# A change to a kernel

A Trainium2 kernel in raw Bass. Each change is traced through the code before it is run; then its result is given, and at the end why.

## The inputs

From the reference program:

~~~python
D_MODEL = 1024
BATCH = 1
SEQ = 512
DEPTH = 1
CHUNK = 64
N_MEM = 256
MIX_WIDTH = D_MODEL
M_WIDTH = MIX_WIDTH // 2
M_HEADS = 4
M_HDIM = M_WIDTH // M_HEADS
M_CONV = 4
F_BIAS_LO = 3.0
F_BIAS_HI = 6.0
R_WIDTH = MIX_WIDTH - M_WIDTH
R_HDIM = 64
R_HEADS = R_WIDTH // R_HDIM
R_DECAY_LORA = 64
R_AAA_LORA = 64
R_GATE_LORA = 160
DECAY_SCALE = math.exp(-0.5)
X_HEADS = 4
X_HDIM = D_MODEL // X_HEADS
D_FF = 2816
FFN_CONV = 3
NORM_EPS = 1e-6
GN_EPS = 64e-5
M_COLS = 4 * M_WIDTH + 2 * M_HEADS
R_COLS = 3 * R_WIDTH + R_DECAY_LORA + R_AAA_LORA + R_GATE_LORA
IN_COLS = M_COLS + R_COLS
MEM_LEN = 256
ROPE_THETA = 500000.0
EPS = 1e-6
NEG = -1e30
Q_BLOCK = 128
N_BRANCH = 3
BRANCH_WIDTH = 512
A_HEADS = 8
A_HEAD_DIM = 64
A_ROT = A_HEAD_DIM // 4
IDX_HEADS = 8
IDX_DIM = 64
IDX_ROT = IDX_DIM // 4
TOPK_MAX = 256
B_HEADS = 8
B_NOPE = 64
B_ROPE = 32
B_VDIM = 64
B_QK = B_NOPE + B_ROPE
B_Q_RANK = 384
B_KV_RANK = 256
M_HEAD_DIM = 128
_drawn_inputs = setup_inputs
def setup_inputs(seed=0):
    out = dict(first_inputs(seed))
    for name, value in second_inputs(seed + 1).items():
        if name != "x":
            out[name + "_2"] = value
    return out
def setup_inputs(seed=0):
    import zlib
    import numpy as np
    out = dict(_drawn_inputs(seed))
    spreads = {}
    factors = {'norm_mix': 2.811,
     'm_conv_b': 7.819,
     'm_norm_g': 6.73,
     'r_a0': 3.293,
     'r_kk': 8.0,
     'r_gn_g': 7.506,
     'r_gn_b': 6.72,
     'norm_x': 8.0,
     'norm_mem': 8.0,
     'norm_ffn': 3.866,
     'f_conv_b': 5.644,
     'norm_final': 2.756,
     'g_norm_2': 7.951,
     'g_qn_a_2': 8.0,
     'g_kn_a_2': 8.0,
     'g_cq_2': 8.0,
     'g_ckv_2': 8.0,
     'g_qn_b_2': 8.0,
     'g_kn_b_2': 8.0,
     'g_mem_2': 8.0,
     'g_qn_m_2': 8.0,
     'g_kn_m_2': 8.0}
    for name, (base, spread) in spreads.items():
        noise = np.random.default_rng([zlib.crc32(name.encode()), seed]).standard_normal(out[name].shape)
        drawn = base * np.exp(spread * noise) if base else spread * noise
        out[name] = __import__('jax').numpy.asarray(drawn.astype(out[name].dtype))
    for name, factor in factors.items():
        out[name] = (out[name] * factor).astype(out[name].dtype)
    return out
~~~

## The kernel

This version passes the check below. Parts that the changes do not touch are left out, as marked.

~~~python
import math
from contextlib import ExitStack, contextmanager
import numpy as np
import concourse.bass as bass
from concourse import mybir
F32 = mybir.dt.float32
F32R = mybir.dt.float32r
I32 = mybir.dt.int32
ALU = mybir.AluOpType
ACT = mybir.ActivationFunctionType
AX = mybir.AxisListType.X
P = 128
S = 512
D = 1024
DT = D // P
ST = S // P
# ... lines 17 to 21 left out
MW, MH, MHD = 512, 4, 128
RW, RH, RHD = 512, 8, 64
CH = 64
# ... lines 25 to 31 stand in the diff
DFF = 2816
FT = DFF // P
M_COLS = 4 * MW + 2 * MH
TOPK = 128
AH, AHD, AROT = 8, 64, 16
BH, BNOPE, BROPE, BV, BQK = 8, 64, 32, 64, 96
# ... lines 38 to 44 left out
SLOT = 1024
# ... lines 46 to 50 left out
def padded(blocks, before=0):
    width = before + sum(b[4] for b in blocks)
    return ([(None, 0, 0, 0, before)] if before else []) + blocks + ([(None, 0, 0, 0, P - width)] if width < P else [])
def weight_plan():
    plan = []
# ... lines 56 to 88 left out
            plan.append(("branch", feature_tile("w_branch_2", m * P, P, BW, n * BW)))
# ... lines 90 to 193 left out
    def ge(self, n):
        return self.sem, self.base + n
    def all(self):
        return self.sem, self.base + self.total
class Kernel:
# ... lines 199 to 205 stand in the diff
        return self.counters[name]
    @contextmanager
    def stage(self):
        with self.nc.Block() as block:
            yield block
        for s in self.counters.values():
            s.base += s.total
            s.total = 0
    def sbuf(self, ctx, name, shape, dt=F32):
        return ctx.enter_context(self.nc.sbuf_tensor(name, shape, dt))
# ... lines 216 to 226 left out
    def prefetch(self, sp, used_at_end):
        if used_at_end > self.used_before:
            self.used_before, self.split_at_end = used_at_end, used_at_end + LEAD
        while self.loaded < min(len(self.plan), self.split_at_end + SLOTS):
# ... lines 231 to 234 left out
            sp.dma_start(self.ring[:, t % SLOTS, 0:w], self.weights[t, :, 0:w]).then_inc(self.landed[t % SLOTS], 16)
# ... lines 236 to 254 left out
    def load_small(self, sp, dst, src):
        sp.dma_start(dst, src).then_inc(self.small_landed, 16)
        self.small += 16
# ... lines 258 to 279 left out
def feature_major(x, ktiles=DT, n=S):
    def emit(k, pe, t0, bank, arriving=None):
        for kt in range(ktiles):
# ... lines 283 to 285 left out
            if arriving:
                pe.wait_ge(*arriving.ready(kt))
# ... lines 288 to 291 left out
                last.then_inc(k.tile_used, 1)
    return emit
# ... lines 294 to 300 stand in the diff
        count[job.engine] += 1
        nth.append(count[job.engine])
        slots.append((k.used, k.used + job.tiles))
        k.used += job.tiles
    with k.stage() as block:
        @block.sync
        def _(sp):
            if before:
                before(sp)
            k.prefetch(sp, k.used)
            if after:
                after(sp)
        @block.tensor
        def _(pe):
            if arriving:
                arriving.pe(pe)
            for i, (job, (t0, t1)) in enumerate(zip(jobs, slots)):
                assert all(k.plan[t][0] == job.name for t in range(t0, t1))
                if beside and i == beside_at[1]:
                    pe.wait_ge(*taken[jobs[beside.nt - 1].engine].ge(nth[beside.nt - 1]))
                    beside.pe_sums(pe)
                if beside and i == beside_at[2]:
                    if i > 4:
                        pe.wait_ge(*taken[jobs[4].engine].ge(nth[4]))
# ... lines 325 to 327 left out
                if i >= banks:
                    pe.wait_ge(*taken[jobs[i - banks].engine].ge(nth[i - banks]))
                job.emit(k, pe, t0, k.banks[i % banks], None if i else arriving)
        def take_out(eng, name):
            chain = Chain(eng, k.counter(f"{name}_step"))
            for i, (job, (t0, t1)) in enumerate(zip(jobs, slots)):
# ... lines 334 to 337 left out
                if job.engine == name:
                    eng.wait_ge(k.tile_used, t1)
                    job.take(eng, chain, k.banks[i % banks]).then_inc(*taken[name].inc())
                for j in ([i - 1] if i else []) + ([i] if i == len(jobs) - 1 else []):
                    if name == "act" and jobs[j].then:
                        eng.wait_ge(*taken[jobs[j].engine].ge(nth[j]))
                        jobs[j].then(eng)
        @block.scalar
        def _(act):
            if arriving:
# ... lines 348 to 353 stand in the diff
            if arriving:
                arriving.dve(dve)
            take_out(dve, "dve")
            if beside:
                beside.dve(dve)
        @block.gpsimd
        def _(pool):
            if arriving:
# ... lines 362 to 370 left out
class Background:
    def __init__(self, k, jobs):
        self.k, self.jobs, self.first = k, jobs, k.used
        self.pe_at = self.act_at = 0
        self.alone = len(jobs)
        self.taken = k.taken_in_background
# ... lines 377 to 379 left out
    def pe(self, pe, steps):
        k = self.k
        for at in range(self.pe_at, min(self.pe_at + steps, DT * len(self.jobs))):
            i, kt = divmod(at, DT)
            t = self.first + i
            if kt == 0:
                assert k.plan[t][0] == self.jobs[i][0]
                pe.wait_ge(*k.tile_ready(t))
                before = [j for j in range(i) if self.bank(j) == self.bank(i)]
                if before:
                    pe.wait_ge(k.background_taken, self.taken + before[-1] + 1)
# ... lines 391 to 397 left out
    def take(self, act, i):
        act.wait_ge(self.k.tile_used, self.first + i + 1)
        self.k.nc.scalar.copy(self.jobs[i][1], self.k.banks[self.bank(i)]).then_inc(self.k.background_taken, 1)
    def act(self, act, steps):
        for at in range(self.act_at, min(self.act_at + steps, DT * len(self.jobs))):
            i, kt = divmod(at, DT)
            if kt == 0:
                if i:
# ... lines 406 to 412 stand in the diff
            @block.tensor
            def _(pe):
# ... lines 415 to 422 stand in the diff
            @block.sync
            def _(sp):
                k.prefetch_split(sp)
class Idle:
    def pe(self, pe, steps):
        pass
    def act(self, act, steps):
        pass
# ... lines 431 to 438 left out
        def _(sp):
            if before:
                before(sp)
            k.prefetch(sp, k.used)
# ... lines 443 to 455 left out
        def _(act):
            k.split_high(act, first + n + LEAD)
            act.wait_ge(k.tile_used, first + n)
            for t in range(nt):
                take(act, t, k.banks[t][:, 0:width])
        @block.gpsimd
        def _(pool):
            k.split_low(pool, k.used + LEAD)
class Norms:
# ... lines 465 to 470 left out
        self.tiles = [(g, first, last) + tile for g, (size, members) in enumerate(groups)
                      for first, last, tile in [(m == 0, m == len(members) - 1, t) for m, t in enumerate(members)]]
# ... lines 473 to 495 left out
    def ready(self, i):
        G = self.named
        return G("norm_low").ge((i + 1) // 2) if i % 2 else G("low_dve").ge(i // 2 + 1)
    def all_ready(self, pe):
        for i in range(max(0, len(self.tiles) - 2), len(self.tiles)):
            pe.wait_ge(*self.ready(i))
    def act(self, act, beside=None):
        self.act_squares(act, beside)
        self.act_roots(act)
        if not self.k.split_h:
            self.k.split_high(act, 1)
        self.act_parts(act)
    def act_squares(self, act, beside=None):
        k, nc, G, n, nt, per, tiles = self.k, self.k.nc, self.named, self.n, self.nt, self.per, self.tiles
# ... lines 510 to 520 left out
        k, nc, G, n, nt, per, tiles = self.k, self.k.nc, self.named, self.n, self.nt, self.per, self.tiles
# ... lines 522 to 535 left out
        k, nc, G, n, nt, per, tiles = self.k, self.k.nc, self.named, self.n, self.nt, self.per, self.tiles
# ... lines 537 to 540 left out
    def pool(self, pool):
        self.pool_squares(pool)
        if not self.k.split_l:
            self.k.split_low(pool, 1)
        self.pool_parts(pool)
    def pool_squares(self, pool):
        k, nc, G, n, nt, per, tiles = self.k, self.k.nc, self.named, self.n, self.nt, self.per, self.tiles
# ... lines 548 to 556 left out
        k, nc, G, n, nt, per, tiles = self.k, self.k.nc, self.named, self.n, self.nt, self.per, self.tiles
# ... lines 558 to 563 left out
    def pe(self, pe):
        self.pe_sums(pe)
        self.pe_turns(pe)
    def pe_sums(self, pe):
        k, nc, G, n, nt, per, tiles = self.k, self.k.nc, self.named, self.n, self.nt, self.per, self.tiles
# ... lines 569 to 599 left out
        k, nc, G, n, nt, per, tiles = self.k, self.k.nc, self.named, self.n, self.nt, self.per, self.tiles
# ... lines 601 to 609 left out
    def dve(self, dve, beside=None):
        k, nc, G, n, nt, per, tiles = self.k, self.k.nc, self.named, self.n, self.nt, self.per, self.tiles
# ... lines 612 to 653 left out
        for g, (_, members) in enumerate(self.groups[self.plain:]):
            dve.wait_ge(*G("turned_ready").ge(g + 1))
            for m, (src, dst, rows, gain) in enumerate(members):
                if self.split and i >= self.N:
                    dve.wait_ge(*self.ready(i - self.N))
# ... lines 659 to 671 left out
            def _(sp):
                if beside:
                    beside.sp(sp)
                k.prefetch(sp, k.used)
            @block.scalar
            def _(act):
                norms.act(act, beside)
            @block.gpsimd
            def _(pool):
                norms.pool(pool)
            @block.tensor
            def _(pe):
                norms.pe(pe)
            @block.vector
            def _(dve):
                norms.dve(dve, beside)
# ... lines 688 to 692 left out
def conv(k, dve, chain, bank, dst, weights, bias, tile, taps):
# ... lines 694 to 696 left out
    for j in range(taps - 2, -1, -1):
        lag = taps - 1 - j
        ins = nc.vector.scalar_tensor_tensor(out=dst[:, lag:S], in0=bank[:, 0:S - lag], scalar=k.vec(f"{weights}{j}", tile),
                                             in1=dst[:, lag:S], op0=ALU.mult, op1=ALU.add)
        if j:
            chain(ins)
    return ins
# ... lines 704 to 724 stand in the diff
        for t in range(self.tiles):
            dve.wait_ge(*self.k.counter("silu_ready").ge(t + 1))
            self.k.nc.vector.tensor_tensor(self.z[:, t, :], self.y[:, t, :], self.z[:, t, :],
                                           ALU.mult).then_inc(*self.k.counter("gated_ready").inc())
        for t in range(self.tiles):
            dve.wait_ge(*self.k.counter("high_made").ge(t + 1))
            self.k.nc.vector.tensor_tensor(self.dst.lo[:, t, :], self.z[:, t, :], self.dst.hi[:, t, :].bitcast(F32),
                                           ALU.subtract).then_inc(*self.k.counter("low_made").inc())
class Splitting:
    def __init__(self, k, src, dst, tiles):
        self.k, self.src, self.dst, self.tiles = k, src, dst, tiles
    def ready(self, t):
        return self.k.counter("low_made").ge(t + 1)
    def all_ready(self, pe):
        pe.wait_ge(*self.ready(self.tiles - 1))
    def pe(self, pe):
        pass
    def act(self, act):
        for t in range(self.tiles):
            self.k.nc.scalar.copy(self.dst.hi[:, t, :], self.src[:, t, :]).then_inc(*self.k.counter("high_made").inc())
    def dve(self, dve):
        for t in range(self.tiles):
            dve.wait_ge(*self.k.counter("high_made").ge(t + 1))
            self.k.nc.vector.tensor_tensor(self.dst.lo[:, t, :], self.src[:, t, :], self.dst.hi[:, t, :].bitcast(F32),
                                           ALU.subtract).then_inc(*self.k.counter("low_made").inc())
    def pool(self, pool):
        pass
def mixer(k):
    nc = k.nc
    with ExitStack() as ctx:
        k.y = k.sbuf(ctx, "y", [P, DT, S])
        with ExitStack() as in_ctx:
# ... lines 757 to 760 left out
            lora = k.sbuf(in_ctx, "lora_w", [P, 4, RW])
            decay = k.sbuf(in_ctx, "decay", [P, PAIRS, NCH])
            first = Operands(k, 0, rkv, wd, ad, lora, decay, k.x[:, 0:4, :])
            with ExitStack() as m_ctx:
# ... lines 765 to 768 left out
                with ExitStack() as h_ctx:
                    h = halves(k, h_ctx, "h", [P, DT, S])
# ... lines 771 to 780 stand in the diff
    nc = k.nc
    def later_loads(sp):
        k.load_tables(sp)
        k.load_small(sp, lora[:], k.lora)
    project(k, [Job("m_qk", feature_major(h), "dve", lambda e, c, b, t=t: conv(k, e, c, b, qk[:, t, :], "m_conv_w", "m_conv_b", t, 4),
                    then=lambda act, t=t: nc.scalar.activation(qk[:, t, :], qk[:, t, :], ACT.Silu))
                for t in range(2 * MH)], normed, before=k.load_inputs, after=later_loads)
    with k.stage() as block:
        @block.vector
        def _(dve):
            c = VECTORS["mu_rkv"]
            nc.vector.tensor_scalar(k.keep_share[:], k.vecs[:, c:c + 16], -1.0, 1.0, ALU.mult, ALU.add)
# ... lines 793 to 797 left out
    jobs = [Job("m_o", feature_major(h), "act",
# ... lines 799 to 807 left out
    project(k, jobs, after=lambda sp: sp.wait_ge(*k.tables_landed))
def mlstm(k, qk, v, o, ipre, fpre, wd, gd, first):
    nc = k.nc
    y = k.y
    with ExitStack() as ctx:
# ... lines 813 to 871 left out
        G = k.counter
# ... lines 873 to 886 left out
        def weigh(dve, chain, h, j):
# ... lines 888 to 1008 left out
def rwkv(k, rkv, wd, ad, gd, lora, first):
    nc, G, y = k.nc, k.counter, k.y
    with ExitStack() as ctx:
# ... lines 1012 to 1015 left out
        with ExitStack() as pair_ctx:
            bufs = {n: k.sbuf(pair_ctx, n, [P, 2, ST, P]) for n in ("lbT", "lkT", "mbT", "mkT", "inv", "invT", "tmpU")}
            bufs["z"] = k.sbuf(pair_ctx, "zU", [P, 2, ST, CH])
            turned = k.sbuf(pair_ctx, "turned", [P, 4, ST, P])
# ... lines 1020 to 1031 stand in the diff
        self.k, self.p, self.wd, self.ad, self.lora, self.decay = k, p, wd, ad, lora, decay
        self.alpha, self.rho, self.beta, self.kappa = (values[:, i, :] for i in range(4))
        self.c, self.a, self.t1, self.t2 = (k.x[:, 4 + i, :] for i in range(4))
        self.r, self.kr, self.v = rkv[:, p, :], rkv[:, PAIRS + p, :], rkv[:, 2 * PAIRS + p, :]
    def pe(self, pe, step):
        k, nc, G, lora = self.k, self.k.nc, self.k.counter, self.lora
        w_cols = slice(self.p * P, (self.p + 1) * P)
        if step == 0:
# ... lines 1040 to 1042 left out
            nc.tensor.matmul(k.banks[6], lora[0:64, 1, w_cols], self.ad[:], start=True, stop=True).then_inc(*G("lora_ready").inc())
# ... lines 1044 to 1051 left out
        k, nc, G, p = self.k, self.k.nc, self.k.counter, self.p
# ... lines 1053 to 1067 left out
        k, nc, G, p = self.k, self.k.nc, self.k.counter, self.p
# ... lines 1069 to 1099 left out
def rwkv_units(k, p, own, following, bufs, turned, step_T, gain, query, decay):
    nc, G = k.nc, k.counter
    alpha, rho, beta, kappa, v = own.alpha, own.rho, own.beta, own.kappa, own.v
    ident = k.const("ident")
    lbT, lkT, mbT, mkT, inv, invT, tmp, z = (bufs[n] for n in ("lbT", "lkT", "mbT", "mkT", "inv", "invT", "tmpU", "z"))
# ... lines 1105 to 1126 left out
        def _(act):
            for i in range(4):
                act.wait_ge(*G("turned_ready").ge(i + 1))
                nc.scalar.copy(turned[:, i, :, :], bank[i]).then_inc(*G("turned_taken").inc())
# ... lines 1131 to 1147 left out
    with k.stage() as block:
# ... lines 1149 to 1202 left out
        def _(dve):
            for i, b in enumerate(levels):
                for e in range(2):
                    dve.wait_ge(*G("xcx_ready").ge(2 * i + e + 1))
                    nc.vector.tensor_tensor(inv[:, e], inv[:, e], bank[3 * e + 1], ALU.subtract)
                    nc.vector.tensor_tensor(invT[:, e], invT[:, e], bank[3 * e + 2], ALU.subtract).then_inc(*G("inverse_ready").inc())
                if following and i != 1:
                    following.dve(dve, (0, 2, 3, 4).index(i))
# ... lines 1211 to 1235 left out
        def _(act):
            for e in range(2):
                act.wait_ge(*G("wu_ready").ge(e + 1))
                nc.scalar.mul(wu[:, e], bank[e], -1.0).then_inc(*G("wu_taken").inc())
            act.wait_ge(*G("parts_ready").ge(1))
            nc.scalar.copy(k.y[:, 4 + p, :], k.banks[3])
        @block.vector
        def _(dve):
            dve.wait_ge(*G("parts_ready").ge(1))
            nc.vector.tensor_tensor(query[:, p, :], k.banks[2], rho, ALU.add)
            for q in range(2):
                step, new = (k.banks[b + 2 * q][:, 0:ST * CH].rearrange("p (c k) -> p c k", c=ST) for b in (4, 5))
                for e in range(2):
                    nc.vector.tensor_tensor(step_T[half[e], p, q::2], step[half[e]], over_units(ident[half[e], half[e]]), ALU.add)
                nc.vector.tensor_tensor(gain[:, p, q::2], new, decay[:, p, q::2].unsqueeze(2).to_broadcast([P, ST, CH]), ALU.mult)
def rwkv_recurrence(k, state, step_T, gain, query, decay):
    nc, G = k.nc, k.counter
# ... lines 1253 to 1256 left out
        def _(sp):
            sp.dma_start(k.x[:], k.xT).then_inc(k.small_landed, 16)
            k.small += 16
            sp.wait_ge(k.small_landed, k.small)
# ... lines 1261 to 1290 left out
    nc, G = k.nc, k.counter
# ... lines 1292 to 1306 left out
        def _(act):
            for p in range(PAIRS):
                act.wait_ge(*G("centred_ready").ge(p + 1))
                nc.scalar.activation(t[p], y[p], ACT.Square).then_inc(*G("square_ready").inc())
            for p in range(PAIRS):
                act.wait_ge(*G("var_ready").ge(p + 1))
                nc.scalar.activation(t[p], t[p], ACT.Sqrt).then_inc(*G("root_ready").inc())
# ... lines 1314 to 1343 left out
def attend(k, units, scale, background=Idle(), pace=0):
    nc, G = k.nc, k.counter
    n = len(units)
    scored, maxed, expd, scaled = G("score_ready"), G("max_ready"), G("exp_ready"), G("prob_ready")
    turned, copied, summed, taken = G("turned_ready"), G("turned_taken"), G("sum_ready"), G("out_taken")
# ... lines 1349 to 1443 left out
            def _(pool):
                k.split_low(pool, k.split_h)
            @block.sync
            def _(sp):
                k.prefetch_split(sp)
# ... lines 1449 to 1491 left out
def glu(k, h, arriving, gate, act_t):
    nc = k.nc
    conv_ready, silu_ready = k.counter("conv_ready"), k.counter("silu_ready")
    value_taken, high_made, low_made = k.counter("value_taken"), k.counter("high_made"), k.counter("low_made")
# ... lines 1496 to 1509 left out
    with k.stage() as block:
        @block.sync
        def _(sp):
            k.prefetch(sp, k.used)
        @block.tensor
        def _(pe):
            arriving.pe(pe)
            for f in range(FT):
                for half, taken in enumerate((conv_ready, value_taken)):
                    t = first + 2 * f + half
                    if f >= 4:
                        pe.wait_ge(*taken.ge(f - 3))
                    feature_major(h)(k, pe, t, k.banks[2 * (f % 4) + half], None if f or half else arriving)
        @block.vector
        def _(dve):
            arriving.dve(dve)
            chain = Chain(dve, k.counter("dve_step"))
            for f in range(FT):
                dve.wait_ge(k.tile_used, first + 2 * f + 1)
                if f >= GATES:
                    dve.wait_ge(*low_made.ge(f - GATES + 1))
# ... lines 1531 to 1547 left out
        def _(pool):
            arriving.pool(pool)
            for f in range(FT):
                k.split_low(pool, first + 2 * f + 2 + LEAD)
                if f:
                    low(pool, f - 1)
            low(pool, FT - 1)
class RopeTables:
    def __init__(self, k, ctx, freq, cos, sin, room):
        self.k, self.freq, self.cos, self.sin = k, freq, cos, sin
# ... lines 1558 to 1561 left out
    def dve(self, dve):
        k, nc, G, cos = self.k, self.k.nc, self.k.counter, self.cos
# ... lines 1564 to 1578 left out
        nc.vector.tensor_scalar(cos, cos, top, -top, ALU.min, ALU.max).then_inc(*G("angle_ready").inc())
        dve.wait_ge(*G("abs_ready").ge(1))
        nc.vector.tensor_scalar(cos, cos, -1.0, math.pi / 2, ALU.mult, ALU.add).then_inc(*G("cos_arg_ready").inc())
    def act(self, act):
        k, nc, G = self.k, self.k.nc, self.k.counter
        act.wait_ge(*G("angle_ready").ge(1))
        nc.scalar.activation(self.sin, self.cos, ACT.Sin)
        nc.scalar.activation(self.cos, self.cos, ACT.Abs).then_inc(*G("abs_ready").inc())
        act.wait_ge(*G("cos_arg_ready").ge(1))
        nc.scalar.activation(self.cos, self.cos, ACT.Sin)
def rotate_tiles(k, items, background, gained, gain, room):
    nc, G = k.nc, k.counter
# ... lines 1591 to 1594 left out
    with ExitStack() as ctx:
        tmp = k.sbuf(ctx, k.fresh("turned_half"), [P, 3, S])
        with k.stage() as block:
            @block.tensor
            def _(pe):
                pe.wait_ge(*G("gains_ready").ge(1))
                for i, (x, rows, matrix, cos, sin) in enumerate(items):
                    if i >= 4:
                        pe.wait_ge(*G("sin_taken").ge(i - 3))
                    nc.tensor.matmul(k.banks[i % 4][0:rows, :], matrix, x, start=True, stop=True).then_inc(*G("swapped").inc())
                    background.pe(pe, 1)
            @block.vector
            def _(dve):
                nc.vector.tensor_scalar(gained_matrix, plain_matrix, k.vec(gain, 0, all_rows), None, ALU.mult).then_inc(*G("gains_ready").inc())
                nc.vector.tensor_scalar(gained_cos, plain_cos, k.vec(gain, 0, all_rows), None, ALU.mult).then_inc(*G("gains_ready").inc())
                for i in range(len(items) + 1):
                    if i < len(items):
                        x, rows, matrix, cos, sin = items[i]
# ... lines 1613 to 1617 left out
                    if i:
                        x, rows, matrix, cos, sin = items[i - 1]
# ... lines 1620 to 1623 left out
            def _(act):
                background.act(act, len(items))
            @block.gpsimd
            def _(pool):
                pool.wait_ge(*G("gains_ready").ge(2))
                for i, (x, rows, matrix, cos, sin) in enumerate(items):
                    pool.wait_ge(*G("swapped").ge(i + 1))
                    nc.gpsimd.tensor_tensor(x, x, cos, ALU.mult).then_inc(*G("cos_ready").inc())
                k.split_low(pool, k.split_h)
            @block.sync
            def _(sp):
                k.prefetch_split(sp)
def choose_keys(k, qi, ki, wi, chosen, background):
    nc, G = k.nc, k.counter
    with ExitStack() as ctx:
        r = k.sbuf(ctx, "relu_dots", [P, 4, S])
        top = k.sbuf(ctx, "top8", [P, ST, 8])
        with k.stage() as block:
# ... lines 1642 to 1701 left out
            def _(pool):
                k.split_low(pool, k.split_h)
            @block.sync
            def _(sp):
# ... lines 1706 to 1712 stand in the diff
            dve.wait_ge(*k.counter("gate_ready").ge(m + 1))
            if n == 0:
                return nc.vector.tensor_tensor(merged[:, m, :], bank, sg[:, m, :], ALU.mult)
            chain(nc.vector.tensor_tensor(sg[:, m, :], bank, sg[:, m, :], ALU.mult))
            return nc.vector.tensor_tensor(merged[:, m, :], merged[:, m, :], sg[:, m, :], ALU.add)
# ... lines 1718 to 1725 stand in the diff
        y, z, sg = k.sbuf(ctx, "a_y", [P, 4, S]), k.sbuf(ctx, "a_z", [P, 4, S]), k.sbuf(ctx, "a_gate", [P, DT, S])
        with ExitStack() as at_ctx:
            qk = k.x
            v = k.sbuf(at_ctx, "a_v", [P, ST, AH * AHD])
            chosen = k.sbuf(at_ctx, "a_chosen", [P, ST, S])
            q_scale = k.sbuf(at_ctx, "a_q_scale", [P, ST, AH])
            with ExitStack() as index_ctx:
                qi = k.sbuf(index_ctx, "a_qi", [P, 4, S])
                ki = k.sbuf(index_ctx, "a_ki", [P, S])
                wi = k.sbuf(index_ctx, "a_wi", [P, ST, AH])
                wiT = k.sbuf(index_ctx, "a_wiT", [AH, S])
# ... lines 1737 to 1744 stand in the diff
                    return nc.scalar.copy(qk[:, 0, :], bank)
                jobs = [Job("a_qk", feature_major(k.h), "act", copy(qk[:, t, :]) if t else first_copy) for t in range(8)]
                jobs += [Job("a_qi", feature_major(k.h), "act", copy(qi[:, t, :])) for t in range(4)]
# ... lines 1748 to 1753 left out
                project(k, jobs, rms_norm(k, index_ctx, k.x, k.h, "g_norm_2", room=sg),
                        before=lambda sp: sp.dma_start(k.x_spill, k.x[:]).then_inc(k.spilled, 16))
# ... lines 1756 to 1758 left out
                    def _(pe):
                        for t in range(ST):
                            last = nc.tensor.matmul(k.banks[0][:, t * AH:(t + 1) * AH], wiT[:, t * P:(t + 1) * P],
                                                    k.const("ident", AH)[:, 0:AH], start=True, stop=True)
                        last.then_inc(*k.counter("turned_ready").inc())
                    @block.vector
                    def _(dve):
                        dve.wait_ge(*k.counter("turned_ready").ge(1))
                        nc.vector.tensor_copy(wi[:].rearrange("p t h -> p (t h)"), k.banks[0][:, 0:ST * AH])
                background = gates(k, "a_z", z, sg)
                head_norms(k, [(qk[:, t, :], P, 2, AHD, "g_qn_a_2" if t < 4 else "g_kn_a_2") for t in range(8)],
                           room=sg, kept=(4, q_scale[:], AHD ** -0.5))
                tiles = [qk[:, t, :] for t in range(8)] + [qi[:, t, :] for t in range(4)] + [ki[:]]
# ... lines 1772 to 1778 stand in the diff
                for t in range(ST):
                    keys, tok = (t + 1) * P, slice(t * P, (t + 1) * P)
                    units.append(Unit([(qk[rows, h // 2, tok], qk[rows, 4 + h // 2, 0:keys])], keys,
# ... lines 1782 to 1790 stand in the diff
        y, z, sg = k.sbuf(ctx, "b_y", [P, 4, S]), k.sbuf(ctx, "b_z", [P, 4, S]), k.sbuf(ctx, "b_gate", [P, DT, S])
        with ExitStack() as at_ctx:
# ... lines 1793 to 1795 left out
            rope = slice(BNOPE, BQK)
            q_scale = k.sbuf(at_ctx, "b_q_scale", [P, ST, BH])
            with ExitStack() as c_ctx:
                ch = halves(k, c_ctx, "b_c", [P, 5, S])
                c = q
                jobs = [Job("b_c", feature_major(k.h), "act", lambda e, cc, b, t=t: nc.scalar.copy(c[:, t, :], b)) for t in range(5)]
# ... lines 1802 to 1811 left out
                    def _(sp):
                        k.prefetch(sp, k.used)
# ... lines 1814 to 1824 left out
                    def _(act):
                        k.split_high(act, t + 1 + LEAD)
                        act.wait_ge(k.tile_used, t + 1)
                        for h in range(BH):
                            nc.scalar.copy(key[0:BNOPE, h, :], k.banks[h // 2][BNOPE * (h % 2):BNOPE * (h % 2) + BNOPE, :])
                    @block.gpsimd
                    def _(pool):
                        k.split_low(pool, k.used + LEAD)
                    @block.vector
                    def _(dve):
                        for h in range(BH):
                            nc.vector.tensor_copy(key[rope, h, :], k.rope_key)
                project_tokens(k, "b_uv", ch[:, 3:5, :], S, lambda act, t, b: nc.scalar.copy(v[:, t, :], b), ktiles=2)
            with ExitStack() as rope_ctx:
                cos, sin = k.sbuf(rope_ctx, "cos_b", [P, S]), k.sbuf(rope_ctx, "sin_b", [P, S])
                background = gates(k, "b_z", z, sg)
# ... lines 1841 to 1844 left out
                rotate_tiles(k, [(x[0:BQK, h, :], BQK, k.const("rotate_b", BQK), cos[0:BQK], sin[0:BQK])
                                 for x in (q, key) for h in range(BH)], background, BH, "g_qn_b_2", sg)
            units = []
            for h in range(BH):
                rows = slice(BV * (h % 2), BV * (h % 2) + BV)
                for t in range(ST):
                    keys, tok = (t + 1) * P, slice(t * P, (t + 1) * P)
                    units.append(Unit([(q[0:BQK, h, tok], key[0:BQK, h, 0:keys])], keys,
# ... lines 1853 to 1862 stand in the diff
        y, z, sg = k.sbuf(ctx, "m2_y", [P, 4, S]), k.sbuf(ctx, "m2_z", [P, 4, S]), k.sbuf(ctx, "m2_gate", [P, DT, S])
        with ExitStack() as at_ctx:
# ... lines 1865 to 1867 left out
            with ExitStack() as mem_ctx:
                mem, mem_norm = normed_memory(k, mem_ctx, k.memory_rows, "g_mem_2")
                project(k, [Job("m2_q", feature_major(k.h), "act",
                                lambda e, c, b, t=t: nc.scalar.copy(q[:, t, :], b)) for t in range(4)],
                        beside=mem_norm, beside_at=(0, 2, 3))
                project(k, [Job("m2_k", feature_major(mem, n=MEM), "act",
                                lambda e, c, b, t=t: nc.scalar.copy(key[:, t, :], b[:, 0:MEM])) for t in range(4)])
                project_tokens(k, "m2_v", mem, MEM, lambda act, t, b: nc.scalar.copy(value[:, t, :], b),
                               before=lambda sp: sp.dma_start(k.x[:], k.x_spill).then_inc(k.spilled, 16))
            background = gates(k, "m2_z", z, sg)
# ... lines 1878 to 1880 left out
            for h in range(4):
                for t in range(ST):
                    tok = slice(t * P, (t + 1) * P)
# ... lines 1884 to 1891 stand in the diff
        merged = k.sbuf(ctx, "merged", [P, DT, S])
        k.rope_key = k.const("chunk_start")[BNOPE:BQK, :]
# ... lines 1894 to 1902 stand in the diff
            for m in range(DT):
                sp.wait_ge(*k.counter("bank_taken_dve").ge(m + 1))
                sp.dma_start(k.out[:, m, :], k.x[:, m, :]).then_inc(k.stored, 16)
            sp.wait_ge(k.stored, 16 * DT)
        with k.stage() as block:
            @block.sync
# ... lines 1909 to 1918 stand in the diff
        k.x = k.sbuf(ctx, "x", [P, DT, S])
        k.parts = k.sbuf(ctx, "parts", [P, PARTS, 2, SLOT], F32R)
        psum = ctx.enter_context(nc.psum_tensor("banks", [P, 8, 512], F32))
        k.psum = psum
        k.banks = [psum[:, b, :] for b in range(8)]
# ... lines 1924 to 1926 left out
        k.spilled = ctx.enter_context(nc.semaphore("spilled"))
        k.x_spill = nc.dram_tensor("x_spill", (P, DT, S), F32, kind="Internal").ap()
        k.xT, k.split_h, k.split_l, k.used_before, k.split_at_end = xT, 0, 0, 0, 0
        k.tile_used = ctx.enter_context(nc.semaphore("tile_used"))
        x_landed = [ctx.enter_context(nc.semaphore(f"x_half{i}_landed")) for i in range(2)]
        tables_landed = ctx.enter_context(nc.semaphore("tables_landed"))
        k.background_taken, k.taken_in_background = ctx.enter_context(nc.semaphore("background_taken")), 0
        k.small_landed = ctx.enter_context(nc.semaphore("small_landed"))
        k.stored = ctx.enter_context(nc.semaphore("out_stored"))
        k.lora, k.memT, k.mem2T, k.positions = lora, memT, mem2T, positions
        def load_inputs(sp):
            for half, sem in enumerate(x_landed):
                part = slice(half * DT // 2, (half + 1) * DT // 2)
                sp.dma_start(k.x[:, part, :], xT[:, part, :]).then_inc(sem, 16)
                if half == 0:
                    sp.dma_start(k.consts[:, 0:2 * P], constants[:, 0:2 * P]).then_inc(tables_landed, 16)
                    sp.dma_start(k.vecs[:], vectors).then_inc(tables_landed, 16)
        def load_tables(sp):
            sp.dma_start(k.consts[:, 2 * P:], constants[:, 2 * P:]).then_inc(tables_landed, 16)
# ... lines 1946 to 1971 stand in the diff
    weights = np.zeros((len(plan), P, SLOT), np.float32)
    mats = {n: np.asarray(inputs[n][0]) for n in ("w_in", "w_out", "x_wq", "x_wkv", "x_wo", "f_up", "f_down",
                                      "w_in_2", "w_uq_2", "w_ukv_2", "w_mem_kv_2", "w_branch_2", "w_out_2")}
    mats["w_branch_2"] = mats["w_branch_2"].reshape(-1, D)
    for t, (_, blocks) in enumerate(plan):
# ... lines 1977 to 1983 left out
    lora = np.zeros((P, 4, RW), np.float32)
    lora[:64, 0], lora[:64, 1] = inputs["r_w_up"][0], inputs["r_a_up"][0]
    lora[:, 2], lora[:LORA_G - P, 3] = inputs["r_g_up"][0, :P], inputs["r_g_up"][0, P:]
    vectors = vector_table(inputs)
    constants, const_at = constant_table()
    arrays = {
        "weights": weights, "vectors": vectors, "constants": constants, "xT": tiles(inputs["x"][0]),
        "memT": tiles(inputs["mem"][0]), "mem2T": tiles(inputs["mem_2"][0]), "lora": lora,
        "positions": np.ascontiguousarray(inputs["positions_2"]),
    }
# ... lines 1994 to 2000 stand in the diff
~~~

## The check

Each version is built for the chip and then run in the instruction-level simulator with its race detector on. The run must end, and the outputs must be finite and agree with the reference within bounds. A version can fail by a data race, a semaphore race, a deadlock, NaN or inf, wrong values, a read of memory that it has not written, or a refusal by the build. The simulator fills memory that was never written with NaN and refuses most reads of bytes that still belong to an earlier tile.

## Change 1, to the kernel above

~~~diff
--- before.py
+++ after.py
@@ -25,7 +25,7 @@
 NCH = S // CH
 PAIRS = RW // P
 LORA_G = 160
-CHOOSE_STEPS = 56
+CHOOSE_STEPS = 64
 GATES = 4
 DECAY = math.exp(-0.5)
 XH, XHD = 4, 256
@@ -199,7 +199,6 @@
     def __init__(self, nc, ctx):
         self.nc, self.ctx, self.counters, self.names = nc, ctx, {}, 0
         self.small = 0
-        self.dumped = False
     def counter(self, name):
         if name not in self.counters:
             self.counters[name] = Counter(self.ctx.enter_context(self.nc.semaphore(name)))
@@ -294,7 +293,7 @@
 class Job:
     def __init__(self, name, emit, engine, take, tiles=1, then=None):
         self.name, self.emit, self.engine, self.take, self.tiles, self.then = name, emit, engine, take, tiles, then
-def project(k, jobs, arriving=None, before=None, after=None, banks=8, beside=None, beside_at=None):
+def project(k, jobs, arriving=None, before=None, after=None, banks=8, beside=None, beside_at=None, first_act=None):
     taken = {"act": k.counter("bank_taken_act"), "dve": k.counter("bank_taken_dve")}
     count, nth, slots = {"act": 0, "dve": 0}, [], []
     for job in jobs:
@@ -348,6 +347,8 @@
                 if slots[0][0]:
                     k.split_high(act, slots[0][0] + LEAD)
                 arriving.act(act)
+            if first_act:
+                first_act(act)
             take_out(act, "act")
         @block.vector
         def _(dve):
@@ -406,7 +407,7 @@
                     self.take(act, i - 1)
                 self.k.split_high(act, self.first + i + 1 + LEAD)
             self.act_at = at + 1
-    def finish(self):
+    def finish(self, gating):
         k, rest = self.k, DT * len(self.jobs)
         self.alone = -(-self.pe_at // DT)
         with k.stage() as block:
@@ -415,8 +416,14 @@
                 self.pe(pe, rest)
             @block.scalar
             def _(act):
+                self.act(act, max(0, gating.tiles * DT + 1 - self.act_at))
+                act.wait_ge(k.background_taken, self.taken + gating.tiles)
+                gating.act_gated(act)
                 self.act(act, rest)
                 self.take(act, len(self.jobs) - 1)
+            @block.vector
+            def _(dve):
+                gating.dve(dve)
             @block.gpsimd
             def _(pool):
                 k.split_low(pool, k.split_h)
@@ -704,21 +711,15 @@
 class Gating:
     def __init__(self, k, y, z, sg, dst, tiles):
         self.k, self.y, self.z, self.sg, self.dst, self.tiles = k, y, z, sg, dst, tiles
-    def ready(self, t):
-        return self.k.counter("low_made").ge(t + 1)
-    def all_ready(self, pe):
-        pe.wait_ge(*self.ready(self.tiles - 1))
-    def pe(self, pe):
-        pass
-    def pool(self, pool):
-        pass
-    def act(self, act):
+    def act_gated(self, act):
         G = self.k.counter
         for t in range(self.tiles):
             self.k.nc.scalar.activation(self.z[:, t, :], self.z[:, t, :], ACT.Silu).then_inc(*G("silu_ready").inc())
         for t in range(self.tiles):
             act.wait_ge(*G("gated_ready").ge(t + 1))
             self.k.nc.scalar.copy(self.dst.hi[:, t, :], self.z[:, t, :]).then_inc(*G("high_made").inc())
+    def act_gates(self, act):
+        G = self.k.counter
         for m in range(DT):
             self.k.nc.scalar.activation(self.sg[:, m, :], self.sg[:, m, :], ACT.Sigmoid).then_inc(*G("gate_ready").inc())
     def dve(self, dve):
@@ -771,10 +772,7 @@
                     normed = rms_norm(k, h_ctx, k.x, h, "norm_mix", room=rkv, landed=k.inputs_landed)
                     mixer_inputs(k, h, normed, lora, qk, v, o, ipre, fpre, rkv, wd, ad, gd)
                 mlstm(k, qk, v, o, ipre, fpre, wd, gd, first)
-                if dump(k, "ym", k.y[:, 0:4, :]): return
             rwkv(k, rkv, wd, ad, gd, lora, first)
-            if k.dumped: return
-            if dump(k, "y", k.y[:]): return
         yh = halves(k, ctx, "y_parts", [P, DT, S])
         add_to_x(k, "w_out", yh, arriving=Splitting(k, k.y, yh, DT))
 def mixer_inputs(k, h, normed, lora, qk, v, o, ipre, fpre, rkv, wd, ad, gd):
@@ -1020,12 +1018,9 @@
             values = [k.x[:, 0:4, :], k.sbuf(pair_ctx, "odd_operands", [P, 4, S])]
             pairs = [first] + [Operands(k, p, rkv, wd, ad, lora, decay, values[p % 2]) for p in range(1, PAIRS)]
             for p in range(PAIRS):
-                if p == 0 and dump(k, "ops0", k.x[:]): return
                 rwkv_units(k, p, pairs[p], pairs[p + 1] if p + 1 < PAIRS else None, bufs, turned, step_T, gain, query, decay)
-                if p == 0 and dump(k, "inv0", bufs["invT"][:].rearrange("p a b c -> p (a b c)")): return
         state = k.sbuf(ctx, "state", [P, NCH, PAIRS, CH])
         rwkv_recurrence(k, state, step_T, gain, query, decay)
-        if dump(k, "yscan", k.y[:, 4:8, :]): return
         rwkv_finish(k, rkv, gd, lora, k.sbuf(ctx, "finish", [P, 4, S]))
 class Operands:
     def __init__(self, k, p, rkv, wd, ad, lora, decay, values):
@@ -1706,7 +1701,7 @@
                 k.prefetch_split(sp)
 def gates(k, name, z, sg):
     return Background(k, [(name, z[:, t, :]) for t in range(BW // P)] + [("gate", sg[:, m, :]) for m in range(DT)])
-def close_branch(k, n, y, z, sg, merged, before=None):
+def close_branch(k, n, y, z, sg, merged, background, before=None):
     nc = k.nc
     def weigh(m):
         def take(dve, chain, bank):
@@ -1718,8 +1713,10 @@
         return take
     with ExitStack() as ctx:
         yh = halves(k, ctx, k.fresh("gated"), [P, 4, S])
-        project(k, [Job("branch", feature_major(yh, 4), "dve", weigh(m)) for m in range(DT)],
-                Gating(k, y, z, sg, yh, 4), before)
+        gating = Gating(k, y, z, sg, yh, 4)
+        background.finish(gating)
+        project(k, [Job("branch", feature_major(yh, 4), "dve", weigh(m)) for m in range(DT)], before=before,
+                first_act=gating.act_gates)
 def sparse_branch(k, merged):
     nc = k.nc
     with ExitStack() as ctx:
@@ -1737,8 +1734,6 @@
                 cos, sin = k.sbuf(index_ctx, "cos_a", [P, S]), k.sbuf(index_ctx, "sin_a", [P, S])
                 norm_stage(k, [(D, [(k.x[:, t, :], k.x[:, t, :], P, k.vec("norm_final", t)) for t in range(DT)])],
                            room=merged, beside=RopeTables(k, index_ctx, "freq_a", cos[:], sin[:], sg))
-                if dump(k, "x4", k.x[:]): return
-                if dump(k, "rope", cos[:]): return
                 copy = lambda dst: (lambda e, c, b: nc.scalar.copy(dst, b[0:dst.shape[0], :]))
                 def first_copy(act, chain, bank):
                     act.wait_ge(k.spilled, 16)
@@ -1772,7 +1767,6 @@
                 rotate_tiles(k, [(x, P, k.const("rotate_a"), cos[:], sin[:]) for x in tiles], background,
                              4, "g_qn_a_2", sg)
                 choose_keys(k, qi, ki, wi[:], chosen, background)
-            if dump(k, "chosen", chosen[:]): return
             units = []
             for h in range(AH):
                 rows = slice(AHD * (h % 2), AHD * (h % 2) + AHD)
@@ -1782,9 +1776,7 @@
                                       [lambda c, h=h: v[:, c, h * AHD:(h + 1) * AHD]], AHD,
                                       y[rows, h // 2, :], AHD * (h % 2), chosen[:, t, 0:keys], q_scale[:, t, h:h + 1]))
             attend(k, units, AHD ** -0.5, background, 1)
-            background.finish()
-            if dump(k, "oa", y[:]): return
-        close_branch(k, 0, y, z, sg, merged)
+        close_branch(k, 0, y, z, sg, merged, background)
 def latent_branch(k, merged):
     nc = k.nc
     with ExitStack() as ctx:
@@ -1853,10 +1845,8 @@
                                       [lambda c, h=h: v[:, c, h * BV:(h + 1) * BV]], BV,
                                       y[rows, h // 2, :], BV * (h % 2), k.const("causal")[:, S - keys:S], q_scale[:, t, h:h + 1]))
             attend(k, units, BQK ** -0.5, background, 1)
-            background.finish()
-            if dump(k, "ob", y[:]): return
         k.memory_rows = k.x[:, 0:DT * MEM // S, :].rearrange("p a (b n) -> p (a b) n", n=MEM)
-        close_branch(k, 1, y, z, sg, merged, before=lambda sp: k.load_small(sp, k.memory_rows, k.mem2T))
+        close_branch(k, 1, y, z, sg, merged, background, before=lambda sp: k.load_small(sp, k.memory_rows, k.mem2T))
 def memory_branch(k, merged):
     nc = k.nc
     with ExitStack() as ctx:
@@ -1884,8 +1874,7 @@
                     units.append(Unit([(q[:, h, tok], key[:, h, :])], MEM,
                                       [lambda c, h=h: value[:, c, h * P:(h + 1) * P]], P, y[:, h, :]))
             attend(k, units, P ** -0.5, background, 1)
-            background.finish()
-        close_branch(k, 2, y, z, sg, merged)
+        close_branch(k, 2, y, z, sg, merged, background)
 def second_block(k):
     nc = k.nc
     with ExitStack() as ctx:
@@ -1894,9 +1883,7 @@
         with ExitStack() as h_ctx:
             k.h = halves(k, h_ctx, k.fresh("h"), [P, DT, S])
             sparse_branch(k, merged)
-            if k.dumped: return
             latent_branch(k, merged)
-            if k.dumped: return
             memory_branch(k, merged)
         mh = halves(k, ctx, "merged_parts", [P, DT, S])
         def store(sp):
@@ -1909,10 +1896,10 @@
             def _(sp):
                 sp.wait_ge(k.spilled, 32)
         add_to_x(k, "w_out_2", mh, arriving=Splitting(k, merged, mh, DT), after=store)
-def build(nc, weights, vectors, constants, xT, memT, mem2T, lora, positions, out, plan, const_at, n_vec, stop=None):
+def build(nc, weights, vectors, constants, xT, memT, mem2T, lora, positions, out, plan, const_at, n_vec):
     with ExitStack() as ctx:
         k = Kernel(nc, ctx)
-        k.plan, k.weights, k.const_at, k.loaded, k.used, k.stop, k.out = plan, weights, const_at, 0, 0, stop, out
+        k.plan, k.weights, k.const_at, k.loaded, k.used, k.out = plan, weights, const_at, 0, 0, out
         k.ring = k.sbuf(ctx, "ring", [P, SLOTS, SLOT])
         k.consts = k.sbuf(ctx, "consts", [P, constants.shape[1]])
         k.vecs = k.sbuf(ctx, "vecs", [P, n_vec])
@@ -1946,26 +1933,12 @@
         k.load_inputs, k.load_tables, k.tables_landed = load_inputs, load_tables, (tables_landed, 48)
         k.inputs_landed = lambda i: (tables_landed, 32) if i is None else (x_landed[i * 2 // DT], 16)
         stages(k)
-def dump(k, name, ap):
-    if k.stop == name:
-        with k.stage() as block:
-            @block.sync
-            def _(sp):
-                n = ap.shape[0]
-                sp.dma_start(k.out.rearrange("p t n -> p (t n)")[0:n, 0:ap.free_size()], ap).then_inc(k.stored, 16)
-                sp.wait_ge(k.stored, 16)
-        k.dumped = True
-        return True
 def stages(k):
     mixer(k)
-    if k.dumped: return
-    if dump(k, "x1", k.x[:]): return
     memory_attention(k)
-    if dump(k, "x2", k.x[:]): return
     conv_glu(k)
-    if dump(k, "x3", k.x[:]): return
     second_block(k)
-def kernel(stop=None, **inputs):
+def kernel(**inputs):
     import concourse.bacc as _bacc
     from concourse.bass_utils import run_bass_kernel_spmd as _run
     plan = weight_plan()
@@ -1994,7 +1967,7 @@
     nc = _bacc.Bacc("TRN2", target_bir_lowering=False, num_devices=1)
     args = [nc.dram_tensor(n, a.shape, mybir.dt.from_np(a.dtype), kind="ExternalInput").ap() for n, a in arrays.items()]
     out = nc.dram_tensor("outT", (P, DT, S), F32, kind="ExternalOutput").ap()
-    build(nc, *args, out, plan, const_at, vectors.shape[1], stop)
+    build(nc, *args, out, plan, const_at, vectors.shape[1])
     r = _run(nc, [arrays], core_ids=[0])
     got = np.asarray(r.results[0]["outT"])
     return np.ascontiguousarray(got.transpose(1, 0, 2).reshape(D, S).T)[None]
~~~

### Trace

**Step 1. Hunks in order.**
- `CHOOSE_STEPS` goes from 56 to 64. It sets a number of background matmul steps in `choose_keys`.
- `self.dumped`, `dump`, `k.stop`, the `stop` arguments and all `if dump(...)` and `if k.dumped` lines go.
- `project` gets `first_act`, called on ScalarE after the `arriving` part and before `take_out(act, "act")`.
- `Background.finish` takes `gating`. ScalarE gets a partial `self.act`, a wait on `background_taken` and `gating.act_gated`. A VectorE body is new.
- `Gating` loses `ready`, `all_ready`, `pe` and `pool`. Its `act` is split into `act_gated` (z, dst.hi) and `act_gates` (sg).
- `close_branch` takes `background`, allocates `yh`, calls `background.finish(gating)`, then calls `project` without `arriving`.
- The three branches call `finish` after `at_ctx` has closed instead of inside it.

**Step 2. Does the partial `self.act` take exactly the z tiles?** `gates` makes 4 jobs into `z[:, 0..3, :]`, then 8 into `sg`, so 12 jobs and 96 steps. `gating.tiles * DT + 1` is 33. From act_at = 16 the call runs 17 steps, at = 16 to 32.
- at = 16: i = 2, kt = 0, so take(1) and a split up to first + 3 + LEAD.
- at = 24: take(2).
- at = 32: i = 4, kt = 0, so take(3) and a split up to first + 5 + LEAD.

With act_at = 0 it runs 0 to 32 and takes 0, 1, 2, 3. With act_at at 33 or above the step count is 0 and take(3) was issued in an earlier stage. All z tiles are issued in each case.

**Step 3. Is the copy into z complete before Silu reads it?** Issue order on ScalarE need not make a write visible. The added `act.wait_ge(k.background_taken, self.taken + gating.tiles)` asks for base + 4. The copy of job j increments by 1, on one in-order engine, so base + 4 arrives with job 3's completion. `self.taken` is the same base that the PE wait `self.taken + before[-1] + 1` uses. The line closes the read after write for all four tiles. The semaphore has one incrementing engine, so no different increment can stand in for it.

**Step 4. Are later takes still complete?** After gating, `self.act(act, rest)` runs from 33 to 95: take(4) at 40, take(10) at 88. The explicit take(11) follows. None is repeated, since `act_at` advances with each step. If act_at was already 96, the loop is empty and only take(11) runs, as the old sequence did.

**Step 5. Can the pause on ScalarE deadlock?** PE may stop on a bank (`background_taken`) or on a tile not yet split. ScalarE in `act_gated` waits only for `gated_ready`. VectorE waits for `silu_ready` 1 to 4, which ScalarE issues without any wait between them, then produces `gated_ready`. It then waits for `high_made`, which ScalarE makes right after. Neither engine waits on PE, Pool or SP there. Before it, take(3) needs `tile_used` at first + 4; the split for job 3 was issued at step 24 or earlier, before take(3). No cycle forms in the printed waits. The body of `split_high` is not printed, but its calls keep their order relative to the takes.

**Step 6. Races inside the `finish` stage.** VectorE writes z[t] after `silu_ready` t + 1. ScalarE reads z[t] after `gated_ready` t + 1. VectorE reads hi[t] after `high_made` t + 1 and z[t], which it wrote itself: its product's completion incremented `gated_ready`, which ScalarE waited for before making `high_made`, so that chain orders it. Background takes now write only sg[0..7], disjoint from z. Gating touches no PSUM, so VectorE adds no bank conflict beside PE and the takes.

**Step 7. Where does `yh` lie?** `finish` now runs after `at_ctx` closes, so `yh` may take the bytes of q, keys or values. Those were last used in `attend`, whose stage ended. Background matmuls read `k.h` and parts; the takes write z and sg. All live outside `at_ctx`. In the latent branch `background` is created under `rope_ctx`, but its targets are the outer z and sg. `yh` beside y, z and sg is the same live set that the old `close_branch` had, so space does not grow.

**Step 8. The later project.** Removed with `arriving` are the PE waits on `low_made` and the early `split_high(act, slots[0][0] + LEAD)`. hi and lo are now written in the `finish` stage, and the `nc.Block()` end in `stage()` comes before PE reads them. Is that boundary enough? y, written in `attend`, and sg, taken in `finish`, cross such boundaries with no other wait. The weight splits remain in `take_out` and in the pool body, part of them in lines not printed; a project with no `arriving`, such as `m2_k`, needs them and runs. PE then waits for each tile through those splits. ScalarE's eight sigmoids have no wait, so they only delay the splits.

**Step 9. sg and the counters.** `act_gates` raises `gate_ready` 1 to 8 in the project stage. `weigh` waits with `gate_ready.ge(m + 1)` in that same stage, so both use one base. `act_gates` defines its own `G`. `silu_ready`, `gated_ready` and `high_made` are raised and waited for in the `finish` stage, and `low_made` is raised there; `stage()` moves their bases afterwards. Sigmoid of sg runs after all takes, including take(11), through the stage end.

**Step 10. `CHOOSE_STEPS`.** In the sparse branch 13 rotate steps plus 64 give 77 where 69 stood. Both end inside a job (77: job 9, kt 5; 69: job 8, kt 5). `attend` has 32 units, so either would pass 96 and be capped by `min(...)`. How `choose_keys` spreads the steps is not printed. The bounded loops, the bank wait and the tile wait apply per step and not per total. The larger total therefore shows no printed hazard.

**Step 11. Names and operands.** `close_branch` receives `background` in all three calls, with `before` by keyword in the latent call. `project` gets `before` and `first_act` by keyword, with `arriving` at None. The removed `Gating` methods were reached through `arriving`, no longer passed. `Splitting` has its own. Operands of the moved instructions are unchanged. The load of `memory_rows` into `k.x` still comes after `attend` and `finish`.

**Step 12. Weighing.** No fault follows from the printed lines. The riskiest new access is the Silu over z just after background copies; the `background_taken` wait at taken + 4 closes it. Next is PE's unguarded read of `yh`, closed by the stage end. The remaining doubt lies in the unprinted splitting and `choose_keys` code. The forecast is that the version passes.

Verdict before the run: it passes the check (chance of passing: 90 in 100).

### Result

The version passed the check.

## Why change 1 passed

A near version failed with a data race:

~~~text
RaceCondition: Single-core race (core 0)
READ(m2_z) without proper synchronization with prior op WRITE(m2_z) which is Activation instruction #1008, but this READ is only synchronized with Activation instructions through #1007.
Prior Instruction I-16020 : ACT TensorCopy wait:S[tile_used]>=225 out=[dt.float32@m2_z_set+512:[[2048, 128], [1, 512]]] in=[dt.float32@banks_set+3584:[[4096, 128], [1, 512]]]  update:S[background_taken]++1
Current Instruction I-16035 : ACT Activation out=[dt.float32@m2_z_set+512:[[2048, 128], [1, 512]]] in=[dt.float32@m2_z_set+512:[[2048, 128], [1, 512]], 0, 1, 0] func=ActivationFunctionType.Silu  update:S[silu_ready]++1
~~~

From that version to this one (the hunks that bear on the fault; 11 others are left out):

~~~diff
--- before.py
+++ after.py
@@ -419,4 +418,5 @@
             def _(act):
                 self.act(act, max(0, gating.tiles * DT + 1 - self.act_at))
+                act.wait_ge(k.background_taken, self.taken + gating.tiles)
                 gating.act_gated(act)
                 self.act(act, rest)
~~~

The weakest place is `Background.finish`, where ScalarE copies the last z tiles out of PSUM and then applies Silu to them in place. In the memory branch, 16 units at a pace of 1 would leave `act_at` at 16. `max(0, gating.tiles * DT + 1 - self.act_at)` is then 17 steps, which issue take(1), take(2) and take(3) just before the Silus. How `attend` spreads its steps is not printed, so the 16 is likely rather than shown.

Issue order on one engine does not finish the earlier write. The near version lacked `act.wait_ge(k.background_taken, self.taken + gating.tiles)`. Its message names the pair: the ACT TensorCopy I-16020 writes `m2_z_set+512`, which is tile 1, and the Silu I-16035 reads and writes the same bytes. That fits take(1) being the first copy in this stage.

Each copy raises `background_taken` by 1 at completion, so taken + 4 covers jobs 0 to 3. The deciding rule comes from the message: a read must be synchronized with the earlier write even on its own engine. The Trainium skill's VectorE page measures stale same-engine reads without a semaphore, including a ScalarE accumulator output used as the next `scale`. The kernel before the change ran Silu in the later `project` stage, so the stage end protected it.

On a chip. No chip run of this version is shown, and a pass in the simulator leaves that open.

The trace in hindsight. The forecast was right. Step 3 decided it: it asked whether the copies into z had completed before Silu and closed the question with the added wait at base + 4, exactly the line that the near version lacked. Step 2's count of 17 steps from `act_at` 16 matches tile 1 in the message. Steps 8 and 10 rested partly on left-out lines: the splits inside `take_out` and the Pool body, the pacing in `attend`, and the spread of steps in `choose_keys`. The pass settles those doubts for the simulator.

To carry over. When an in-place activation moves into the same stage as the same engine's copies that fill its buffer, look for a wait on the last copy's completion count. The stage end that ordered them before no longer stands between them.
